# A change to a kernel

A Trainium2 kernel in Tile. Each change is traced through the code before it is run; then its result is given, and at the end why.

## The inputs

From the reference program:

~~~python
D_MODEL = 2048
BATCH = 1
SEQ = 512
DEPTH = 1
MEM_LEN = 256
ML_HEADS = 4
ML_QK = 256
ML_V = 512
ML_CHUNK = 64
CONV_W = 4
ML_QK_W = ML_HEADS * ML_QK
ML_V_W = ML_HEADS * ML_V
FOX_HEADS = 16
FOX_HD = 128
FOX_W = FOX_HEADS * FOX_HD
Q_BLOCK = 128
X_HEADS = 4
X_HD = D_MODEL // X_HEADS
PEER_HEADS = 8
N_KEYS = 128
N_EXPERTS = N_KEYS * N_KEYS
PEER_DK = 256
PEER_TOPK = 16
PEER_TOK_BLOCK = 128
LN_EPS = 1e-5
DN_ALPHA = (2 * DEPTH) ** 0.25
DN_BETA = (8 * DEPTH) ** -0.25
SPLIT_SIZES = (ML_QK_W, ML_QK_W, ML_V_W, ML_V_W, ML_HEADS, ML_HEADS,
               FOX_W, FOX_W, FOX_W, FOX_HEADS, D_MODEL, D_MODEL)
IN_PROJ_W = sum(SPLIT_SIZES)
kernel_name = 'hybrid_mlstm_fox_peer_deepnorm'
F32 = jnp.float32
_drawn_inputs = setup_inputs
def setup_inputs(seed: int = 0) -> dict:
    key = jax.random.key(seed)
    ks = jax.random.split(key, 24)
    nrm = lambda k, shape, s: jax.random.normal(k, shape, F32) * s
    dinv = D_MODEL ** -0.5
    gate_b = jnp.stack([nrm(ks[5], (DEPTH, ML_HEADS), 0.1),
                        jnp.linspace(3.0, 6.0, ML_HEADS)[None, :] + nrm(ks[6], (DEPTH, ML_HEADS), 0.1)], axis=1)
    return {
        'x': jax.random.normal(ks[0], (BATCH, SEQ, D_MODEL), F32),
        'mem': jax.random.normal(ks[1], (BATCH, MEM_LEN, D_MODEL), F32),
        'w_in': nrm(ks[2], (DEPTH, D_MODEL, IN_PROJ_W), dinv),
        'ml_conv_w': nrm(ks[3], (DEPTH, CONV_W, 2 * ML_QK_W), CONV_W ** -0.5),
        'ml_conv_b': nrm(ks[4], (DEPTH, 2 * ML_QK_W), 0.02),
        'ml_gate_b': gate_b,
        'ml_norm_w': 1.0 + nrm(ks[7], (DEPTH, ML_V_W), 0.02),
        'fox_f_b': jnp.linspace(1.0, 4.0, FOX_HEADS)[None, :] + nrm(ks[8], (DEPTH, FOX_HEADS), 0.1),
        'w_branch_ml': nrm(ks[9], (DEPTH, ML_V_W, D_MODEL), ML_V_W ** -0.5 * DN_BETA),
        'w_branch_fox': nrm(ks[10], (DEPTH, FOX_W, D_MODEL), FOX_W ** -0.5 * DN_BETA),
        'w_out': nrm(ks[11], (DEPTH, D_MODEL, D_MODEL), dinv * DN_BETA),
        'w_xq': nrm(ks[12], (DEPTH, D_MODEL, D_MODEL), dinv),
        'w_xkv': nrm(ks[13], (DEPTH, D_MODEL, 2 * D_MODEL), dinv),
        'w_xo': nrm(ks[14], (DEPTH, D_MODEL, D_MODEL), dinv * DN_BETA),
        'peer_wq': nrm(ks[15], (DEPTH, D_MODEL, PEER_HEADS * PEER_DK), dinv),
        'peer_sub_keys': nrm(ks[16], (DEPTH, PEER_HEADS, 2, N_KEYS, PEER_DK // 2), (PEER_DK // 2) ** -0.5),
        'peer_u': nrm(ks[17], (DEPTH, N_EXPERTS, D_MODEL), dinv),
        'peer_v': nrm(ks[18], (DEPTH, N_EXPERTS, D_MODEL), DN_BETA * PEER_HEADS ** -0.5),
        'ln_w': 1.0 + nrm(ks[19], (DEPTH, 3, D_MODEL), 0.02),
        'ln_b': nrm(ks[20], (DEPTH, 3, D_MODEL), 0.02),
    }
def setup_inputs(seed=0):
    import zlib
    import numpy as np
    out = dict(_drawn_inputs(seed))
    spreads = {}
    factors = {'ml_conv_b': 8.0, 'ml_norm_w': 8.0}
    for name, (base, spread) in spreads.items():
        noise = np.random.default_rng([zlib.crc32(name.encode()), seed]).standard_normal(out[name].shape)
        drawn = base * np.exp(spread * noise) if base else spread * noise
        out[name] = __import__('jax').numpy.asarray(drawn.astype(out[name].dtype))
    for name, factor in factors.items():
        out[name] = (out[name] * factor).astype(out[name].dtype)
    return out
~~~

## The kernel

This version passes the check below. Parts that the changes do not touch are left out, as marked.

~~~python
import math
from contextlib import ExitStack
import numpy as np
import concourse.bass as bass
import concourse.tile as tile
from concourse import mybir
from concourse.masks import make_identity
F32 = mybir.dt.float32
F32R = mybir.dt.float32r
BF16 = mybir.dt.bfloat16
I32 = mybir.dt.int32
U32 = mybir.dt.uint32
# ... lines 13 to 15 left out
PSUM = bass.MemoryType.PSUM
DRAM = bass.MemoryType.DRAM
P = 128
S = 512
D = 2048
NK = D // P
MEM = 256
TB = S // P
# ... lines 24 to 27 left out
NDENSE = 384
# ... lines 29 to 33 left out
FQ, FK, FV, FF = 6152, 8200, 10248, 12296
GML, GFX = 12312, 14360
def build(tc, I, out, dbg=None):
    nc = tc.nc
    dbg = dbg or {}
# ... lines 39 to 58 stand in the diff
            return h, l
        def act_pair(tag):
            return pair(apool if tag == "A" else bpool, tag, [P, 512], 32)
        ident = cp.tile([P, P], F32, tag="ident", name="ident")
        make_identity(nc, ident)
        identb = cp.tile([P, P], BF16, tag="identb", name="identb")
        nc.vector.tensor_copy(identb, ident)
        caus = cp.tile([P, P], F32, tag="caus", name="caus")
        nc.gpsimd.memset(caus, 1.0)
        nc.gpsimd.affine_select(out=caus, in_=caus, pattern=[[1, P]], compare_op=ALU.is_ge,
                                fill=0.0, base=0, channel_multiplier=-1)
        maskb = cp.tile([P, P], BF16, tag="maskb", name="maskb")
        nc.gpsimd.memset(maskb, 0.0)
        nc.gpsimd.affine_select(out=maskb, in_=maskb, pattern=[[-1, P]], compare_op=ALU.is_ge,
                                fill=NEG, base=0, channel_multiplier=1)
        ones = cp.tile([P, 1], F32, tag="ones", name="ones")
        nc.vector.memset(ones, 1.0)
        def const_in(name, shape):
            t = cp.tile(shape, F32, tag=name, name="c_" + name)
            nc.gpsimd.dma_start(t, I[name])
            return t
        gbias = const_in("gate_b", [36, 2])
        convw = const_in("conv_w", [P, 16, 4])
        convb = const_in("conv_b", [P, 16])
# ... lines 83 to 109 stand in the diff
                    for s in range(4):
                        c = slice(kk * 512 + s * P, kk * 512 + (s + 1) * P)
                        mm3(banks[s][:, :n], wh[:, c], wl[:, c], xh, xl, k == 0, k == 15)
            for s in range(4):
                evac(s, banks[s])
        def group_as(src, X, nt, evac):
            banks = [mm_bank() for _ in range(nt)]
            for kt in range(8):
                wh, wl = load_w(src[kt])
                for kk in range(2):
                    k = 2 * kt + kk
                    xh, xl = X[k]
                    c = slice(kk * 512, (kk + 1) * 512)
                    for t in range(nt):
                        tt = slice(t * P, (t + 1) * P)
                        mm3(banks[t], xh[:, tt], xl[:, tt], wh[:, c], wl[:, c], k == 0, k == 15)
            for t in range(nt):
                evac(t, banks[t])
        def rstd(o, var, t):
            v, w = t[:, 0:1], t[:, 1:2]
            nc.vector.tensor_scalar(v, var, EPS, None, op0=ALU.add)
            nc.scalar.activation(w, v, AF.Ln)
            nc.scalar.activation(w, w, AF.Exp, scale=-0.5)
            nc.vector.tensor_mul(v, v, w)
            nc.vector.tensor_mul(v, v, w)
            nc.vector.tensor_scalar(v, v, -0.5, 1.5, op0=ALU.mult, op1=ALU.add)
            nc.vector.tensor_mul(o, v, w)
        sc_ml = dp.tile([4, S], F32, tag="sc_ml", name="sc_ml")
        sc_fx = dp.tile([16, S], F32, tag="sc_fx", name="sc_fx")
        cols = cp.tile([P, 2, TB, 4], F32, tag="cols", name="cols")
        X = []
# ... lines 141 to 147 stand in the diff
                    k = 2 * kt + kk
                    r = raw[:, kk * 512:(kk + 1) * 512]
                    xh, xl = act_pair("A")
                    split(xh, xl, r)
                    X.append((xh, xl))
                    nc.tensor.matmul(pa[:36, :], gw[:, k, 0:36], r, start=k == 0, stop=k == 15)
                    nc.tensor.matmul(pb[:36, :], gw[:, k, 36:72], r, start=k == 0, stop=k == 15)
            def gt(n):
                return gp.tile([36, S], F32, tag=n, name="g_" + n)
            z, a, e, u, F, gi, M, m = (gt(n) for n in ("z", "a", "e", "u", "F", "gi", "M", "m"))
            nc.scalar.activation(z, pa[:36, :], AF.Identity, bias=gbias[:, 0:1])
            nc.scalar.activation(gi[32:36], pb[32:36, :], AF.Identity, bias=gbias[32:36, 1:2])
            nc.vector.scalar_tensor_tensor(a, z, -1.0, z, op0=ALU.mult, op1=ALU.max)
            nc.scalar.activation(e, a, AF.Exp, scale=-1.0)
            nc.vector.tensor_scalar(u, e, 1.0, None, op0=ALU.add)
            nc.scalar.activation(a, u, AF.Ln)
            nc.vector.scalar_tensor_tensor(e, u, 1.0, e, op0=ALU.subtract, op1=ALU.subtract)
# ... lines 165 to 167 left out
            nc.vector.scalar_tensor_tensor(z, z, 0.0, a, op0=ALU.min, op1=ALU.subtract)
# ... lines 169 to 175 left out
            nc.vector.tensor_scalar(M[s4], M[s4], -1.0, None, op0=ALU.mult)
            nc.vector.tensor_scalar(F, F, -1.0, None, op0=ALU.mult)
            nc.gpsimd.dma_start(sc_ml, M[s4])
            nc.gpsimd.dma_start(sc_fx, F[0:16])
            pt = sm_bank()
            for tb in range(TB):
                for w, src in enumerate((gi, m)):
                    o = (w * TB + tb) * 4
                    nc.tensor.transpose(pt[:, o:o + 4], src[s4, tb * P:(tb + 1) * P], ident[s4, 32:36])
# ... lines 185 to 188 left out
        wi = I["w_in"]
        hT = []
        mg = dp.tile([16, P, S], F32, tag="mg", name="mg")
        with tc.tile_pool(name="ml", bufs=1, reuse_waits="tile") as mp:
            def mt(tag, bufs, shape=(P, 512)):
                return mp.tile(list(shape), F32, tag=tag, bufs=bufs, name=nm(tag))
            for h in range(ML_H):
# ... lines 196 to 212 stand in the diff
                    nc.scalar.activation(ot[t], b, AF.Sigmoid)
                group_ws(wi[3 * h], X, S, ev_qk)
                group_as(wi[3 * h + 1], X, TB, ev_v)
                nM = mt("nM", 1)
                nc.gpsimd.dma_start(nM, sc_ml[h].partition_broadcast(P))
                pts = []
                for sb in range(TB):
                    n = S - sb * P
                    bank = sm_bank()
                    for c in range(2):
                        nc.tensor.matmul(bank[:, :n], qk[2 + c][:, sb * P:(sb + 1) * P], qk[c][:, sb * P:],
                                         start=c == 0, stop=c == 1)
                    pt = mt("pt", 4)
                    nc.vector.tensor_scalar(pt[:, :n], nM[:, sb * P:], cols[:, 0, sb, h:h + 1], 0.0,
                                            op0=ALU.add, op1=ALU.min)
                    nc.scalar.activation(pt[:, :n], pt[:, :n], AF.Exp)
                    nc.vector.tensor_mul(pt[:, :P], pt[:, :P], caus)
                    nc.vector.scalar_tensor_tensor(pt[:, :n], bank[:, :n], ML_DK ** -0.5, pt[:, :n],
                                                   op0=ALU.mult, op1=ALU.mult)
                    pts.append(pt)
# ... lines 233 to 242 left out
                for tb in range(TB):
# ... lines 244 to 247 left out
                    st = mp.tile([P, 16], F32, tag="st", bufs=4, name=nm("st"))
# ... lines 249 to 286 left out
        with tc.tile_pool(name="fx", bufs=1, reuse_waits="tile") as fp:
            def ft(tag, bufs, shape=(P, 512)):
                return fp.tile(list(shape), F32, tag=tag, bufs=bufs, name=nm(tag))
            def fox_head(h, qT, kT, vts, off):
                nF = ft("nF", 2)
                nc.gpsimd.dma_start(nF, sc_fx[h].partition_broadcast(P))
                pr = []
                for qb in range(TB):
# ... lines 295 to 299 left out
                    st = fp.tile([P, 4], F32, tag="st", bufs=8, name=nm("fst"))
# ... lines 301 to 328 left out
            for qd in range(4):
                qs, ks, vs = {}, {}, {}
                def ev_q(s, b, qs=qs):
# ... lines 332 to 344 left out
            for g in range(4):
                def ev_g(s, b):
                    t = ft("c", 17)
                    nc.scalar.activation(t, b, AF.Sigmoid)
                    sgf.append(t)
                group_ws(wi[28 + g], X, S, ev_g)
            G = []
            for g in range(4):
                def ev_b(s, b, g=g):
# ... lines 354 to 359 left out
                    split(a, b2, t)
                    G.append((a, b2))
                    if "merged" in dbg:
                        nc.sync.dma_start(dbg["merged"][g * 4 + s], t)
# ... lines 364 to 371 stand in the diff
            def res_tile(pool, tag, bufs):
                return pool.tile([P, 512], F32, tag=tag, bufs=bufs, name=nm("res"))
            def residual(src, X, W, alloc):
                r = [[None] * 4 for _ in range(TB)]
                sts = [xp.tile([P, 32], F32, tag="st", bufs=8, name=nm("rst")) for _ in range(TB)]
                for g in range(4):
                    def ev(t, b, g=g):
                        xr = xt("row", 2)
                        nc.gpsimd.dma_start(xr, src(t, g))
                        r[t][g] = alloc()
                        nc.vector.scalar_tensor_tensor(r[t][g], xr, ALPHA, b, op0=ALU.mult, op1=ALU.add)
                        nc.vector.bn_stats(sts[t][:, 6 * g:6 * g + 6], r[t][g])
                    group_as(W[g], X, TB, ev)
                return r, sts
            def norm(r, sts, i, dst):
                for t in range(TB):
                    st = sts[t]
                    nc.vector.bn_aggr(st[:, 24:26], st[:, 0:24])
                    rstd(st[:, 26:27], st[:, 25:26], st[:, 28:30])
                    for g in range(4):
                        nc.vector.tensor_scalar(r[t][g], r[t][g], st[:, 24:25], st[:, 26:27],
                                                op0=ALU.subtract, op1=ALU.mult)
                o = []
                for c in range(NK):
                    bank = sm_bank()
                    for t in range(TB):
                        nc.tensor.transpose(bank[:, t * P:(t + 1) * P], r[t][c // 4][:, (c % 4) * P:(c % 4 + 1) * P],
# ... lines 399 to 406 stand in the diff
                    w, bb = xt("row", 2), xt("row", 2)
# ... lines 408 to 420 stand in the diff
                nc.sync.dma_start(raw[:, :512], I["memT"][kt])
                a, b = act_pair("B")
# ... lines 423 to 428 stand in the diff
                kTs.append(kt2)
                def ev_k(s, b, kt2=kt2):
                    nc.vector.tensor_copy(kt2[s // 2][:, (s % 2) * MEM:(s % 2 + 1) * MEM], b[:, :MEM])
                group_ws(I["w_xkv"][g], MT, MEM, ev_k)
            for g in range(4):
                v2 = []
                vts.append(v2)
                def ev_v(t, b, v2=v2):
                    v2.append(xt("c", 16))
                    nc.scalar.copy(v2[t], b)
                group_as(I["w_xkv"][4 + g], MT, 2, ev_v)
            O = []
            for h in range(X_H):
                q = []
                def ev_q(s, b, q=q):
# ... lines 444 to 467 stand in the diff
                    for m in range(2):
                        nc.tensor.matmul(bank, vts[h][m][:, c * P:(c + 1) * P], pT[m], start=m == 0, stop=m == 1)
                    a, b = act_pair("A" if h == 3 else "B")
# ... lines 471 to 477 stand in the diff
            nc.sync.dma_start(dbg["x1"], x1d)
            nc.sync.dma_start(dbg["x2"], x2d)
# ... lines 480 to 490 stand in the diff
        ioti = pp.tile([P, P], I32, tag="ioti", name="ioti")
        nc.gpsimd.iota(ioti, pattern=[[1, P]], base=0, channel_multiplier=0)
        nc.vector.tensor_copy(iota, ioti)
        sel = {n: [pp.tile([P, P], F32, tag=f"{n}{t}", name=f"sel_{n}{t}") for t in range(TB)]
               for n in ("i0", "i1", "g")}
        tk = ExitStack()
        tp = tk.enter_context(tc.tile_pool(name="topk", bufs=1, reuse_waits="tile"))
        keysT = tp.tile([P, 16, P], F32, tag="keysT", name="keysT")
        nc.gpsimd.dma_start(keysT, I["keysT"])
        def top16(vals, n, v, ix):
            nc.vector.max(out=v[:, 0:8], in_=vals)
            nc.vector.max_index(out=ix[:, 0:8], in_max=v[:, 0:8], in_values=vals)
            m = tp.tile([P, 256], F32, tag="rep", bufs=2, name=nm("rep"))
            nc.vector.match_replace(out=m[:, :n], in_to_replace=v[:, 0:8], in_values=vals, imm_value=-3.4e38)
            nc.vector.max(out=v[:, 8:16], in_=m[:, :n])
            nc.vector.max_index(out=ix[:, 8:16], in_max=v[:, 8:16], in_values=m[:, :n])
        def select(t, h0, bank):
            def w(tag, shape, dt=F32):
                return tp.tile([P] + list(shape), dt, tag=tag, bufs=2, name=nm(tag))
            v, ix = w("v", [4, 16]), w("ix", [4, 16], U32)
            for j in range(4):
                top16(bank[:, j * P:(j + 1) * P], P, v[:, j], ix[:, j])
            ixf = w("ixf", [4, 16])
            nc.vector.tensor_copy(ixf, ix)
            cand = w("cand", [2, 16, 16])
# ... lines 516 to 522 stand in the diff
                top16(cand[:, j].rearrange("p a b -> p (a b)"), 256, b[:, j], pos[:, j])
            pi = w("pi", [2, 2, 16], U32)
            nc.vector.tensor_scalar(pi[:, 0], pos, 4, None, op0=ALU.logical_shift_right)
# ... lines 526 to 537 stand in the diff
            nc.vector.tensor_tensor(e, b, b[:, :, 0:1].to_broadcast([P, 2, 16]), op=ALU.subtract)
            nc.scalar.activation(e, e, AF.Exp)
            nc.vector.tensor_reduce(out=sm, in_=e, axis=AX.X, op=ALU.add)
            nc.vector.reciprocal(sm, sm)
            nc.vector.tensor_tensor(sel["g"][t][:, sl].rearrange("p (h k) -> p h k", h=2), e,
                                    sm.unsqueeze(2).to_broadcast([P, 2, 16]), op=ALU.mult)
        for g in range(4):
            qT = []
            def ev_q(s, b, qT=qT):
# ... lines 547 to 566 stand in the diff
        selT = {n: gp.tile([P, NDENSE], F32, tag=n + "T", name=n + "T") for n in ("i0", "i1", "g")}
        for t in range(NT):
            bank = o_bank()
            for j, n in enumerate(("i0", "i1", "g")):
                nc.tensor.transpose(bank[:, j * P:(j + 1) * P], sel[n][t], ident)
# ... lines 572 to 594 stand in the diff
                                       op0=ALU.mult, op1=ALU.add)
        nc.vector.tensor_copy(ei, ef)
        nc.vector.tensor_copy(gg, sel["g"][TB - 1])
        if "ei" in dbg:
            nc.sync.dma_start(dbg["ei"], ei)
            nc.sync.dma_start(dbg["gg"], gg)
            nc.sync.dma_start(dbg["gd"], gd)
        pre.close()
        if dbg.get("stop") == 4:
            return
# ... lines 605 to 668 stand in the diff
                a, b = hs[c]
                for t in range(NT):
                    tt = slice(t * P, (t + 1) * P)
                    for g in range(2):
# ... lines 673 to 713 stand in the diff
    return np.ascontiguousarray(w).reshape(n, 8, P, 1024)
def _cols(v):
    v = v.reshape(v.shape[:-1] + (16, P))
    return np.ascontiguousarray(np.moveaxis(v, -1, 0))
def layout(a):
# ... lines 719 to 725 left out
    pieces.append(w[:, GML:GML + D])
    for q in range(4):
        pieces += [w[:, c + 512 * q:c + 512 * q + 512] for c in (FQ, FK, FV)]
    pieces.append(w[:, GFX:GFX + D])
    r["w_in"] = _groups(np.concatenate(pieces, 1))
    gw = np.zeros((D, 72), np.float32)
# ... lines 732 to 735 left out
    gb = np.zeros((36, 2), np.float32)
# ... lines 737 to 743 left out
    r["ln_wT"] = _cols(a["ln_w"][0])
    r["ln_bT"] = _cols(a["ln_b"][0])
    for n, k in (("w_br_ml", "w_branch_ml"), ("w_br_fx", "w_branch_fox"), ("w_out", "w_out"), ("w_xq", "w_xq"),
                 ("w_xkv", "w_xkv"), ("w_xo", "w_xo"), ("peer_wq", "peer_wq")):
# ... lines 748 to 750 left out
    u = a["peer_u"][0]
    r["peer_u"], r["peer_v"] = u, a["peer_v"][0]
    r["uT"] = np.ascontiguousarray(u.reshape(P, P, 2, 8, P).transpose(0, 2, 4, 3, 1)).reshape(P, 2, P, 1024)
    r["ln_w"], r["ln_b"] = a["ln_w"][0], a["ln_b"][0]
    r["memT"] = np.ascontiguousarray(a["mem"][0].T.reshape(8, 2, P, MEM).transpose(0, 2, 1, 3)).reshape(8, P, 2 * MEM)
    return r
def kernel(**inputs):
    import concourse.bacc as bacc
    from concourse.bass_utils import run_bass_kernel_spmd
    nc = bacc.Bacc("TRN2", target_bir_lowering=False, num_devices=1)
    arrays, I = {}, {}
    for name, a in layout({n: np.asarray(v) for n, v in inputs.items()}).items():
# ... lines 763 to 769 stand in the diff
~~~

## The check

Each version is built for the chip and then run in the instruction-level simulator with its race detector on. The run must end, and the outputs must be finite and agree with the reference within bounds. A version can fail by a data race, a semaphore race, a deadlock, NaN or inf, wrong values, a read of memory that it has not written, or a refusal by the build. The simulator fills memory that was never written with NaN and refuses most reads of bytes that still belong to an earlier tile. Tile gives a tile its slot at its first write; tiles of one tag take their slots in the order in which the code first writes them, while other ready work may be reordered; a deadlock over slots is found when the kernel is built.

## Change 1, to the kernel above

~~~diff
--- before.py
+++ after.py
@@ -39,20 +39,22 @@
     with ExitStack() as ctx:
         cp = ctx.enter_context(tc.tile_pool(name="const", bufs=1))
         dp = ctx.enter_context(tc.tile_pool(name="scratch", bufs=1, space=DRAM))
-        ps_ctx = ctx.enter_context(ExitStack())
-        ps = ps_ctx.enter_context(tc.tile_pool(name="ps", bufs=1, space=PSUM))
+        ps = ctx.enter_context(tc.tile_pool(name="ps", bufs=1, space=PSUM))
         wp = ctx.enter_context(tc.tile_pool(name="w", bufs=1))
         apool = ctx.enter_context(tc.tile_pool(name="acts_a", bufs=1))
         phase_a = ctx.enter_context(ExitStack())
         bpool = phase_a.enter_context(tc.tile_pool(name="acts_b", bufs=1))
-        cnt = [0]
+        cnt, turn = [0], [0]
         def nm(s):
             cnt[0] += 1
             return f"{s}_{cnt[0]}"
         def mm_bank():
             return ps.tile([P, 512], F32, tag="mm", bufs=5, name=nm("mm"))
         def sm_bank():
-            return ps.tile([P, 512], F32, tag="sm", bufs=3, name=nm("sm"))
+            turn[0] = (turn[0] + 1) % 3
+            if turn[0] == 2:
+                return ps.tile([P, 512], F32, tag="s1", bufs=1, name=nm("sm"))
+            return ps.tile([P, 512], F32, tag="s2", bufs=2, name=nm("sm"))
         def pair(pool, tag, shape, bufs):
             h = pool.tile(shape, F32R, tag=tag, bufs=bufs, name=nm(tag + "h"))
             l = pool.tile(shape, F32R, tag=tag, bufs=bufs, name=nm(tag + "l"))
@@ -83,27 +85,31 @@
         normw = const_in("norm_w", [P, 16])
         lnwT = const_in("ln_wT", [P, 3, 16])
         lnbT = const_in("ln_bT", [P, 3, 16])
-        def split(hi, lo, src):
+        def split(hi, lo, src, pool=False):
             nc.scalar.copy(hi, src)
-            nc.vector.tensor_sub(lo, src, hi.bitcast(F32))
+            if pool:
+                nc.gpsimd.scalar_tensor_tensor(lo, src, 1.0, hi.bitcast(F32), op0=ALU.mult, op1=ALU.subtract)
+                return None
+            return nc.vector.tensor_sub(lo, src, hi.bitcast(F32))
         def load_raw(src):
             raw = wp.tile([P, 1024], F32, tag="raw", bufs=3, name=nm("raw"))
             nc.sync.dma_start(raw, src)
             return raw
-        def load_w(src):
+        def load_w(src, pool=False):
             raw = load_raw(src)
             hi = wp.tile([P, 1024], F32R, tag="whi", bufs=2, name=nm("whi"))
             lo = wp.tile([P, 1024], F32R, tag="wlo", bufs=2, name=nm("wlo"))
-            split(hi, lo, raw)
+            split(hi, lo, raw, pool)
             return hi, lo
         def mm3(o, wh, wl, xh, xl, first, last):
-            nc.tensor.matmul(o, wh, xh, start=first, stop=False)
+            i = nc.tensor.matmul(o, wh, xh, start=first, stop=False)
             nc.tensor.matmul(o, wh, xl, start=False, stop=False)
             nc.tensor.matmul(o, wl, xh, start=False, stop=last)
-        def group_ws(src, X, n, evac):
+            return i
+        def group_ws(src, X, n, evac, pool=False):
             banks = [mm_bank() for _ in range(4)]
             for kt in range(8):
-                wh, wl = load_w(src[kt])
+                wh, wl = load_w(src[kt], pool and kt % 2 == 1)
                 for kk in range(2):
                     k = 2 * kt + kk
                     xh, xl = X[k]
@@ -141,7 +147,7 @@
         with tc.tile_pool(name="gates", bufs=1, reuse_waits="tile") as gp:
             gw = gp.tile([P, 16, 72], F32, tag="gw", name="gw")
             nc.scalar.dma_start(gw, I["gate_w"])
-            pa, pb = sm_bank(), sm_bank()
+            pa, pb = mm_bank(), mm_bank()
             for kt in range(8):
                 raw = load_raw(I["xT"][kt])
                 for kk in range(2):
@@ -196,17 +202,21 @@
                 qk = {}
                 def ev_qk(s, b, h=h, qk=qk):
                     j = (h * 2 + s) if s < 2 else (8 + h * 2 + s - 2)
-                    t = mt("pre", 2)
-                    nc.scalar.activation(t, b, AF.Identity, scale=convw[:, j, 3:4], bias=convb[:, j:j + 1])
+                    t = mt("pre", 4)
+                    if s % 2:
+                        nc.scalar.copy(t, b)
+                    else:
+                        nc.vector.tensor_copy(t, b)
+                    q = mt("qk", 6)
+                    nc.vector.tensor_scalar(q, t, convw[:, j, 3:4], convb[:, j:j + 1], op0=ALU.mult, op1=ALU.add)
                     for d in (1, 2, 3):
-                        nc.vector.scalar_tensor_tensor(t[:, d:], b[:, :S - d], convw[:, j, 3 - d:4 - d], t[:, d:],
+                        nc.vector.scalar_tensor_tensor(q[:, d:], t[:, :S - d], convw[:, j, 3 - d:4 - d], q[:, d:],
                                                        op0=ALU.mult, op1=ALU.add)
-                    q = mt("qk", 6)
-                    nc.scalar.activation(q, t, AF.Silu)
+                    nc.scalar.activation(q, q, AF.Silu)
                     qk[s] = q
                 vt, ot = {}, {}
                 def ev_v(t, b, vt=vt):
-                    vt[t] = mt("v", 6)
+                    vt[t] = mt("v", 5)
                     nc.vector.tensor_copy(vt[t], b)
                 def ev_o(t, b, ot=ot):
                     ot[t] = mt("o", 4)
@@ -364,8 +374,8 @@
                 group_ws(I["w_br_fx"][g], yT, S, ev_b)
         if dbg.get("stop") == 2:
             return
-        x1d = dp.tile([TB, 4, P, 512], F32, tag="x1d", name="x1d")
-        x2d = dp.tile([TB, 4, P, 512], F32, tag="x2d", name="x2d")
+        x1d = dp.tile([TB, P, 4, 512], F32, tag="x1d", name="x1d")
+        x2d = dp.tile([TB, P, 4, 512], F32, tag="x2d", name="x2d")
         with tc.tile_pool(name="xa", bufs=1, reuse_waits="tile") as xp:
             def xt(tag, bufs, n=512):
                 return xp.tile([P, n], F32, tag=tag, bufs=bufs, name=nm(tag))
@@ -399,8 +409,11 @@
                                             ident)
                     a, b = act_pair("A")
                     w, bb = lnwT[:, i, c:c + 1], lnbT[:, i, c:c + 1]
-                    f = xt("pT", 4)
-                    nc.vector.tensor_scalar(f, bank, w, bb, op0=ALU.mult, op1=ALU.add)
+                    f = xt("pT", 3)
+                    if c % 2:
+                        nc.scalar.activation(f, bank, AF.Identity, scale=w, bias=bb)
+                    else:
+                        nc.vector.tensor_scalar(f, bank, w, bb, op0=ALU.mult, op1=ALU.add)
                     split(a, b, f)
                     o.append((a, b))
                 for g in range(4):
@@ -408,13 +421,10 @@
                     nc.gpsimd.dma_start(w, I["ln_w"][i, g * 512:(g + 1) * 512].partition_broadcast(P))
                     nc.gpsimd.dma_start(bb, I["ln_b"][i, g * 512:(g + 1) * 512].partition_broadcast(P))
                     for t in range(TB):
-                        nc.vector.tensor_mul(r[t][g], r[t][g], w)
-                        nc.vector.tensor_add(r[t][g], r[t][g], bb)
-                        nc.gpsimd.dma_start(dst[t, g], r[t][g])
+                        nc.gpsimd.scalar_tensor_tensor(r[t][g], r[t][g], 1.0, w, op0=ALU.mult, op1=ALU.mult)
+                        nc.gpsimd.scalar_tensor_tensor(r[t][g], r[t][g], 1.0, bb, op0=ALU.mult, op1=ALU.add)
+                        nc.gpsimd.dma_start(dst[t, :, g], r[t][g])
                 return o
-            r, sts = residual(lambda t, g: I["x"][t * P:(t + 1) * P, g * 512:(g + 1) * 512], G, I["w_out"],
-                              lambda: res_tile(bpool, "B", 32))
-            X1 = norm(r, sts, 0, x1d)
             MT = []
             for kt in range(8):
                 raw = wp.tile([P, 1024], F32, tag="raw", bufs=3, name=nm("raw"))
@@ -423,6 +433,9 @@
                 split(a, b, raw[:, :512])
                 for kk in range(2):
                     MT.append((a[:, kk * MEM:(kk + 1) * MEM], b[:, kk * MEM:(kk + 1) * MEM]))
+            r, sts = residual(lambda t, g: I["x"][t * P:(t + 1) * P, g * 512:(g + 1) * 512], G, I["w_out"],
+                              lambda: res_tile(bpool, "B", 32))
+            X1 = norm(r, sts, 0, x1d)
             kTs, vts = [], []
             for g in range(4):
                 kt2 = [xt("c", 16), xt("c", 16)]
@@ -444,24 +457,26 @@
                     q.append(res_tile(bpool, "B", 32))
                     nc.scalar.activation(q[s], b, AF.Copy, scale=X_D ** -0.5)
                 group_ws(I["w_xq"][h], X1, S, ev_q)
-                tbank = [sm_bank(), sm_bank()]
+                pr = []
                 for qb in range(TB):
                     bank = sm_bank()
                     for c in range(4):
                         nc.tensor.matmul(bank[:, :MEM], q[c][:, qb * P:(qb + 1) * P],
                                          kTs[h][c // 2][:, (c % 2) * MEM:(c % 2 + 1) * MEM], start=c == 0, stop=c == 3)
                     st = xp.tile([P, 4], F32, tag="xst", bufs=4, name=nm("xst"))
-                    p = xt("p", 3, MEM)
+                    p = xt("p", 5, MEM)
                     nc.vector.tensor_reduce(out=st[:, 0:1], in_=bank[:, :MEM], axis=AX.X, op=ALU.max, negate=True)
                     nc.scalar.activation(p, bank[:, :MEM], AF.Exp, bias=st[:, 0:1], accum_out=st[:, 1:2])
                     nc.vector.reciprocal(st[:, 2:3], st[:, 1:2])
                     nc.vector.tensor_scalar(p, p, st[:, 2:3], None, op0=ALU.mult)
-                    for m in range(2):
-                        nc.tensor.transpose(tbank[m][:, qb * P:(qb + 1) * P], p[:, m * P:(m + 1) * P], ident)
+                    pr.append(p)
                 pT = []
                 for m in range(2):
-                    t = xt("pT", 4)
-                    nc.vector.tensor_copy(t, tbank[m])
+                    bank = sm_bank()
+                    for qb in range(TB):
+                        nc.tensor.transpose(bank[:, qb * P:(qb + 1) * P], pr[qb][:, m * P:(m + 1) * P], ident)
+                    t = xt("pT", 3)
+                    nc.vector.tensor_copy(t, bank)
                     pT.append(t)
                 for c in range(4):
                     bank = sm_bank()
@@ -471,7 +486,7 @@
                     nc.scalar.copy(a, bank)
                     nc.vector.tensor_sub(b, bank, a.bitcast(F32))
                     O.append((a, b))
-            r, sts = residual(lambda t, g: x1d[t, g], O, I["w_xo"], lambda: res_tile(xp, "c", 16))
+            r, sts = residual(lambda t, g: x1d[t, :, g], O, I["w_xo"], lambda: res_tile(xp, "c", 16))
             X2 = norm(r, sts, 1, x2d)
         phase_a.close()
         if "x1" in dbg:
@@ -480,11 +495,12 @@
         if dbg.get("stop") == 3:
             return
         NC_ = PKEYS
-        gd = dp.tile([NC_, P, NDENSE], F32, tag="gd", name="gd")
+        gd = dp.tile([NDENSE // 64, P, NC_, 64], F32, tag="gd", name="gd")
         keep = ctx.enter_context(tc.tile_pool(name="keep", bufs=1, reuse_waits="tile"))
         ei = keep.tile([P, P], I32, tag="ei", name="ei")
         gg = keep.tile([P, P], F32, tag="gg", name="gg")
         gap = ctx.enter_context(tc.tile_pool(name="gap", bufs=1, reuse_waits="tile"))
+        gad = dp.tile([NC_, P, NDENSE], F32, tag="gad", name="gad")
         pre = ExitStack()
         pp = pre.enter_context(tc.tile_pool(name="pre", bufs=1, reuse_waits="tile"))
         iota = pp.tile([P, P], F32, tag="iota", name="iota")
@@ -516,7 +532,7 @@
             vv = v.rearrange("p (h q) k -> p h q k", q=2)
             ii = ixf.rearrange("p (h q) k -> p h q k", q=2)
             full = [P, 2, 16, 16]
-            nc.vector.tensor_tensor(cand, vv[:, :, 0].unsqueeze(3).to_broadcast(full),
+            nc.gpsimd.tensor_tensor(cand, vv[:, :, 0].unsqueeze(3).to_broadcast(full),
                                     vv[:, :, 1].unsqueeze(2).to_broadcast(full), op=ALU.add)
             b, pos = w("b", [2, 16]), w("pos", [2, 16], U32)
             for j in range(2):
@@ -526,12 +542,15 @@
             nc.vector.tensor_scalar(pi[:, 1], pos, 15, None, op0=ALU.bitwise_and)
             pf = w("pf", [2, 2, 16])
             nc.vector.tensor_copy(pf, pi)
-            it = iota[:, 0:16].unsqueeze(1).unsqueeze(1).to_broadcast(full)
+            it = iota[:, 0:16].unsqueeze(1).to_broadcast([P, 32, 16])
             sl = slice(h0 * 16, h0 * 16 + 32)
             for q, n in ((0, "i0"), (1, "i1")):
                 eq = w("eq", [2, 16, 16])
-                nc.vector.tensor_tensor(eq, pf[:, q].unsqueeze(3).to_broadcast(full), it, op=ALU.is_equal)
-                nc.vector.tensor_mul(eq, eq, ii[:, :, q].unsqueeze(2).to_broadcast(full))
+                nc.gpsimd.scalar_tensor_tensor(
+                    eq.rearrange("p h k a -> p (h k) a"),
+                    pf[:, q].rearrange("p h k -> p (h k)").unsqueeze(2).to_broadcast([P, 32, 16]), 0.0, it,
+                    op0=ALU.add, op1=ALU.is_equal)
+                nc.gpsimd.tensor_mul(eq, eq, ii[:, :, q].unsqueeze(2).to_broadcast(full))
                 nc.vector.tensor_reduce(out=sel[n][t][:, sl].rearrange("p (h k) -> p h k", h=2), in_=eq,
                                         axis=AX.X, op=ALU.add)
             e, sm = w("e", [2, 16]), w("s", [2])
@@ -547,20 +566,22 @@
                 t = tp.tile([P, 512], F32, tag="qT", bufs=6, name=nm("qT"))
                 nc.scalar.copy(t, b)
                 qT.append(t)
-            group_ws(I["peer_wq"][g], X2, S, ev_q)
+            group_ws(I["peer_wq"][g], X2, S, ev_q, pool=g > 0)
             for t in range(TB):
                 bank = sm_bank()
                 for j in range(4):
                     nc.tensor.matmul(bank[:, j * P:(j + 1) * P], qT[j][:, t * P:(t + 1) * P], keysT[:, 4 * g + j, :],
                                      start=True, stop=True)
-                select(t, 2 * g, bank)
+                sc = tp.tile([P, 512], F32, tag="sc", bufs=4, name=nm("sc"))
+                nc.scalar.copy(sc, bank)
+                select(t, 2 * g, sc)
         tk.close()
-        ps_ctx.close()
-        ps = ctx.enter_context(tc.tile_pool(name="ps_b", bufs=1, space=PSUM, reuse_waits="tile"))
         def a_bank():
-            return ps.tile([P, 512], F32, tag="a", bufs=2, name=nm("pa"))
-        def o_bank():
-            return ps.tile([P, 512], F32, tag="o", bufs=6, name=nm("po"))
+            return ps.tile([P, 512], F32, tag="s2", bufs=2, name=nm("pa"))
+        def o_bank(i=0):
+            if i == 5:
+                return ps.tile([P, 512], F32, tag="s1", bufs=1, name=nm("po"))
+            return ps.tile([P, 512], F32, tag="mm", bufs=5, name=nm("po"))
         NT = NDENSE // P
         gs = ExitStack()
         gp = gs.enter_context(tc.tile_pool(name="gbuild", bufs=1, reuse_waits="tile"))
@@ -572,23 +593,24 @@
             for j, n in enumerate(("i0", "i1", "g")):
                 nc.vector.tensor_copy(selT[n][:, t * P:(t + 1) * P], bank[:, j * P:(j + 1) * P])
             for half in range(2):
-                stage = gp.tile([P, NC_, 64], F32, tag="stage", bufs=2, name=nm("stage"))
+                stage = [gp.tile([P, 64, 64], F32, tag="stage", bufs=3, name=nm("stage")) for _ in range(2)]
                 for q in range(16):
                     bank = o_bank()
+                    ta = t * P + half * 64 + q * 4
+                    o1 = gp.tile([P, 4, P], F32, tag="o1", bufs=2, name=nm("o1"))
+                    nc.gpsimd.scalar_tensor_tensor(
+                        o1, iota.unsqueeze(1).to_broadcast([P, 4, P]), 0.0,
+                        selT["i1"][:, ta:ta + 4].unsqueeze(2).to_broadcast([P, 4, P]), op0=ALU.add, op1=ALU.is_equal)
                     for u in range(4):
-                        tt = t * P + half * 64 + q * 4 + u
                         o0 = gp.tile([P, P], F32, tag="o0", bufs=4, name=nm("o0"))
-                        o1 = gp.tile([P, P], F32, tag="o1", bufs=4, name=nm("o1"))
-                        nc.vector.tensor_scalar(o0, iota, selT["i0"][:, tt:tt + 1], selT["g"][:, tt:tt + 1],
-                                                op0=ALU.is_equal, op1=ALU.mult)
-                        nc.vector.tensor_scalar(o1, iota, selT["i1"][:, tt:tt + 1], None, op0=ALU.is_equal)
-                        nc.tensor.matmul(bank[:, u * P:(u + 1) * P], o1, o0, start=True, stop=True)
-                    nc.scalar.copy(stage[:, :, q * 4:q * 4 + 4].rearrange("p c t -> p t c"),
-                                   bank.rearrange("p (t c) -> p t c", t=4))
-                t0 = t * P + half * 64
-                for q in range(4):
-                    cq = slice(q * 32, (q + 1) * 32)
-                    nc.gpsimd.dma_start(gd[cq, :, t0:t0 + 64].rearrange("c p t -> p c t"), stage[:, cq, :])
+                        nc.vector.tensor_scalar(o0, iota, selT["i0"][:, ta + u:ta + u + 1],
+                                                selT["g"][:, ta + u:ta + u + 1], op0=ALU.is_equal, op1=ALU.mult)
+                        built = nc.tensor.matmul(bank[:, u * P:(u + 1) * P], o1[:, u], o0, start=True, stop=True)
+                    for ch in range(2):
+                        nc.scalar.copy(stage[ch][:, :, q * 4:q * 4 + 4].rearrange("p c t -> p t c"),
+                                       bank.rearrange("p (t c) -> p t c", t=4)[:, :, ch * 64:ch * 64 + 64])
+                for ch in range(2):
+                    nc.scalar.dma_start(gd[2 * t + half, :, ch * 64:ch * 64 + 64, :], stage[ch])
         gs.close()
         ef = pp.tile([P, P], F32, tag="ef", name="ef")
         nc.vector.scalar_tensor_tensor(ef, sel["i0"][TB - 1], float(PKEYS), sel["i1"][TB - 1],
@@ -605,64 +627,78 @@
         mn = ctx.enter_context(tc.tile_pool(name="main", bufs=1, reuse_waits="tile"))
         acc = [mn.tile([P, D], F32, tag=f"acc{t}", name=f"acc{t}") for t in range(TB)]
         x2l = mn.tile([P, D], F32, tag="x2l", name="x2l")
-        for t in range(TB):
-            for g in range(4):
-                nc.gpsimd.dma_start(acc[t][:, g * 512:(g + 1) * 512], x2d[t, g])
-        for g in range(4):
-            nc.gpsimd.dma_start(x2l[:, g * 512:(g + 1) * 512], x2d[TB - 1, g])
+        for o, t in [(acc[t], t) for t in range(TB)] + [(x2l, TB - 1)]:
+            nc.sync.dma_start(o, x2d[t].rearrange("p g c -> p (g c)"))
         for t in range(TB):
             nc.scalar.mul(acc[t], acc[t], ALPHA)
-        LOOK = 8
+        LOOK = 32
+        HELD = 4
+        GA = 4
         J = 4
         GB = 8
-        gas, hs = {}, {}
+        gas, hs, paced, gates = {}, {}, {}, [None]
         dots = {}
         def stage_a(c):
             bank = a_bank()
             for kt in range(2):
-                uh, ul = load_w(I["uT"][c, kt])
+                uh, ul = load_w(I["uT"][c, kt], pool=c < LOOK - HELD)
                 for kk in range(8):
                     k = kt * 8 + kk
                     sl = slice(kk * P, (kk + 1) * P)
                     xh, xl = X2[k]
-                    mm3(bank[:, :NDENSE], uh[:, sl], ul[:, sl], xh[:, :NDENSE], xl[:, :NDENSE], k == 0, k == 15)
-            ga = gap.tile([P, NDENSE], F32, tag="ga", bufs=LOOK, name=nm("ga"))
+                    i = mm3(bank[:, :NDENSE], uh[:, sl], ul[:, sl], xh[:, :NDENSE], xl[:, :NDENSE], k == 0, k == 15)
+                    if k == 0 and LOOK - HELD <= c < LOOK:
+                        tc.add_manual_dep(i.ins, built.ins.name, mybir.DependencyInfo(
+                            mybir.DependencyClass.NoSync, mybir.DependencyReason.DATA), reason="held")
+            ga = gap.tile([P, NDENSE], F32, tag="ga", bufs=GA, name=nm("ga"))
             nc.scalar.activation(ga, bank[:, :NDENSE], AF.Gelu)
-            gas[c] = ga
+            if c in spilled:
+                nc.scalar.dma_start(gad[c], ga)
+            else:
+                gas[c] = ga
         def stage_h(c):
-            gt = mn.tile([P, NDENSE], F32, tag="G", bufs=2, name=nm("G"))
-            nc.sync.dma_start(gt, gd[c])
-            ga = gas.pop(c)
-            nc.vector.tensor_mul(ga, ga, gt)
+            if c % 2 == 0:
+                gt = mn.tile([P, NDENSE // 64, 2, 64], F32, tag="G", bufs=2, name=nm("G"))
+                nc.sync.dma_start(gt, gd[:, :, c:c + 2, :].rearrange("b p c t -> p b c t"))
+                gates[0] = gt
+            if c in spilled:
+                ga = mn.tile([P, NDENSE], F32, tag="gb", bufs=2, name=nm("gb"))
+                nc.sync.dma_start(ga, gad[c])
+            else:
+                ga = gas.pop(c)
+            gv = ga.rearrange("p (b t) -> p b t", t=64)
+            nc.vector.tensor_mul(gv, gv, gates[0][:, :, c % 2])
             a, b = pair(gap, "hp", [P, NDENSE], 10)
-            split(a, b, ga)
+            paced[c] = split(a, b, ga)
             hs[c] = (a, b)
-        def gather(table, k):
+        def gather(table, k, c):
             rows = mn.tile([P, D], F32, tag="rows", bufs=2, name=nm("rows"))
-            nc.gpsimd.indirect_dma_start(out=rows, out_offset=None, in_=I[table],
+            i = nc.gpsimd.indirect_dma_start(out=rows, out_offset=None, in_=I[table],
                                          in_offset=bass.IndirectOffsetOnAxis(ap=ei[:, k:k + 1], axis=0))
+            tc.add_manual_dep(i.ins, paced[c].ins.name, mybir.DependencyInfo(
+                mybir.DependencyClass.Sync, mybir.DependencyReason.DATA), reason="pace")
             return rows
-        def gather_u(k):
+        def gather_u(k, c):
             if k % GB == 0:
                 dots[k // GB] = mn.tile([P, 2 * GB], F32, tag="dots", bufs=3, name=nm("dots"))
             d = dots[k // GB]
-            rows = gather("peer_u", k)
+            rows = gather("peer_u", k, c)
             nc.vector.scalar_tensor_tensor(rows, rows, 1.0, x2l, op0=ALU.mult, op1=ALU.mult,
                                            accum_out=d[:, k % GB:k % GB + 1])
             if k % GB == GB - 1:
                 nc.scalar.activation(d[:, GB:], d[:, :GB], AF.Gelu)
                 nc.vector.tensor_mul(d[:, GB:], d[:, GB:], gg[:, k - GB + 1:k + 1])
-        def gather_v(k):
+        def gather_v(k, c):
             d = dots[k // GB]
-            rows = gather("peer_v", k)
+            rows = gather("peer_v", k, c)
             nc.vector.scalar_tensor_tensor(acc[TB - 1], rows, d[:, GB + k % GB:GB + k % GB + 1], acc[TB - 1],
                                            op0=ALU.mult, op1=ALU.add)
         def stage_o(c0, dh, fill):
-            banks = [[o_bank() for _ in range(2)] for _ in range(NT)]
+            banks = [[o_bank(2 * t + g) for g in range(2)] for t in range(NT)]
             for j in range(J):
                 c = c0 + j
                 raw = load_raw(I["peer_v"][c * P:(c + 1) * P, dh * 1024:(dh + 1) * 1024])
-                vh, vl = pair(mn, "v", [P, 1024], 6)
+                vh, vl = pair(gap, "v", [P, 1024], 6)
                 split(vh, vl, raw)
                 if dh == 0:
                     stage_h(c)
@@ -673,41 +709,59 @@
                         gs = slice(g * 512, (g + 1) * 512)
                         mm3(banks[t][g], a[:, tt], b[:, tt], vh[:, gs], vl[:, gs], j == 0, j == J - 1)
                 fill(dh * J + j)
+            last = c0 + J == NC_
+            if last and dh == 0:
+                fin_load()
+                fin_stats(TB - 1, range(4))
+                fin(TB - 1)
             for t in range(NT):
                 for g in range(2):
                     o = acc[t][:, dh * 1024 + g * 512:dh * 1024 + (g + 1) * 512]
                     nc.vector.tensor_add(o, o, banks[t][g])
-        for c in range(J):
-            stage_a(c)
+                if last:
+                    fin_stats(t, range(2 * dh, 2 * dh + 2))
+                    if dh:
+                        fin(t)
+        lw, fst = [], {}
+        def fin_load():
+            for n in ("ln_w", "ln_b"):
+                t = mn.tile([P, D], F32, tag="rows", bufs=2, name=nm("lw"))
+                nc.gpsimd.dma_start(t, I[n][2].partition_broadcast(P))
+                lw.append(t)
+        def fin_stats(t, gs):
+            if t not in fst:
+                fst[t] = mn.tile([P, 32], F32, tag="fst", bufs=4, name=nm("fst"))
+            for g in gs:
+                nc.vector.bn_stats(fst[t][:, 6 * g:6 * g + 6], acc[t][:, g * 512:(g + 1) * 512])
+        def fin(t):
+            st = fst[t]
+            nc.vector.bn_aggr(st[:, 24:26], st[:, 0:24])
+            rstd(st[:, 26:27], st[:, 25:26], st[:, 28:30])
+            for q, eng in ((0, nc.vector), (1, nc.gpsimd)):
+                sl = slice(q * 1024, (q + 1) * 1024)
+                a = acc[t][:, sl]
+                eng.scalar_tensor_tensor(a, a, st[:, 24:25], lw[0][:, sl], op0=ALU.subtract, op1=ALU.mult)
+                eng.scalar_tensor_tensor(a, a, st[:, 26:27], lw[1][:, sl], op0=ALU.mult, op1=ALU.add)
+                nc.sync.dma_start(out[t * P:(t + 1) * P, sl], a)
+        ahead = [min(NC_, LOOK + -(-c * (NC_ - LOOK) // (NC_ - J))) for c in range(NC_)]
+        spilled = {a for c in range(NC_) for a in range(ahead[c - 1] if c else 0, ahead[c]) if a - c >= GA - 1}
+        for a in range(ahead[0]):
+            stage_a(a)
+        jobs, pace = [], [0]
+        for k in range(NC_ + GB):
+            jobs += [(gather_u, k)] * (k < NC_) + [(gather_v, k - GB)] * (k >= GB)
         for c0 in range(0, NC_, J):
             def fill(i, c0=c0):
                 if i % 2:
-                    k = c0 + i // 2
-                    gather_u(k)
-                    if k >= GB:
-                        gather_v(k - GB)
-                    if k + J < NC_:
-                        stage_a(k + J)
+                    c = c0 + i // 2
+                    while pace[0] < len(jobs) and pace[0] * (NC_ - 6) <= c * len(jobs):
+                        f, k = jobs[pace[0]]
+                        f(k, min(c, c0 + J - 1))
+                        pace[0] += 1
+                    for a in range(ahead[c], ahead[c + 1] if c + 1 < NC_ else NC_):
+                        stage_a(a)
             for dh in range(2):
                 stage_o(c0, dh, fill)
-        for k in range(NC_ - GB, NC_):
-            gather_v(k)
-        lw = [mn.tile([P, 1024], F32, tag="v", bufs=6, name=nm("lw")) for _ in range(4)]
-        for j, n in enumerate(("ln_w", "ln_b")):
-            for q in range(2):
-                nc.gpsimd.dma_start(lw[2 * j + q], I[n][2, q * 1024:(q + 1) * 1024].partition_broadcast(P))
-        for t in range(TB):
-            st = mn.tile([P, 32], F32, tag="fst", bufs=4, name=nm("fst"))
-            for g in range(4):
-                nc.vector.bn_stats(st[:, 6 * g:6 * g + 6], acc[t][:, g * 512:(g + 1) * 512])
-            nc.vector.bn_aggr(st[:, 24:26], st[:, 0:24])
-            rstd(st[:, 26:27], st[:, 25:26], st[:, 28:30])
-            for q in range(2):
-                a = acc[t][:, q * 1024:(q + 1) * 1024]
-                nc.vector.tensor_scalar(a, a, st[:, 24:25], st[:, 26:27], op0=ALU.subtract, op1=ALU.mult)
-                nc.vector.tensor_mul(a, a, lw[q])
-                nc.vector.tensor_add(a, a, lw[2 + q])
-                nc.sync.dma_start(out[t * P:(t + 1) * P, q * 1024:(q + 1) * 1024], a)
 def _groups(w):
     n = w.shape[1] // 512
     w = w.reshape(8, 2, P, n, 512).transpose(3, 0, 2, 1, 4)
@@ -763,7 +817,7 @@
         arrays["in_" + name] = a = np.ascontiguousarray(a)
         I[name] = nc.dram_tensor("in_" + name, a.shape, mybir.dt.from_np(a.dtype), kind="ExternalInput").ap()
     out = nc.dram_tensor("out", (S, D), F32, kind="ExternalOutput").ap()
-    with tile.TileContext(nc) as tc:
+    with tile.TileContext(nc, schedule_with_timeline_sim=True) as tc:
         build(tc, I, out)
     r = run_bass_kernel_spmd(nc, [arrays], core_ids=[0])
     return r.results[0]["out"].reshape(1, S, D)
~~~

### Trace

1. Hunks in order.
 - PSUM: one pool `ps`; `sm` (3 bufs) becomes `s1` (1) and `s2` (2) by `turn`.
 - `split`/`load_w`/`group_ws` gain a GpSimd path; `mm3` returns its first matmul. Gate banks `pa, pb` come from `mm`.
 - Convolution: `pre` 4, `v` 5, evacuation first, SiLU in place.
 - `x1d`, `x2d` become `[TB, P, 4, 512]`. `norm` alternates ScalarE/VectorE (`pT` 3) and scales on GpSimd. `MT` moves ahead of the residual.
 - Cross attention keeps four `p` tiles (bufs 5) and transposes afterwards.
 - `gd` becomes `[6, P, 128, 64]`; `gad` is new. `select` works from an SBUF copy `sc`, partly on GpSimd.
 - The gate build uses `stage` pairs (3 bufs) and batched `o1`.
 - Main loop: `LOOK` 32, `ga` 4 with spills, paired gate loads, paced gathers, `v` in `gap`, final norm folded into the last block, scheduler flag.

2. PSUM count: `mm` 5 + `s1` 1 + `s2` 2 = 8 banks, the chip's eight. In `stage_o`, indices 2t+g run 0..5: 0 to 4 take `mm`, 5 takes `s1`. `a_bank` takes `s2` only, so `fill` inside a block never asks for an accumulating bank. The next half-block's banks wait for `tensor_add(o, o, banks[t][g])`, which depends only on earlier work. No cycle.

3. Does the rotation of `sm_bank` strand a held bank? The turns give s2, s1, s2, s2, s1, s2. A holder of `s1` that asked for three more banks would block itself. The old `tbank` pair was held over four more banks; the diff removes it, and each printed user now evacuates its bank before the third following one needs it. `pa` and `pb`, held through 16 k steps, are in `mm`. The fox and part of the mLSTM bodies are left out, so their holds cannot be confirmed.

4. Convolution. `t` holds all 512 columns of `b`; `q` is fully written by `tensor_scalar`, then `q[:, d:] += t[:, :S-d]*w`, d = 1..3. The same sum as before; SiLU in place is elementwise. `v` needs 4 live per head of 5.

5. mLSTM space. Visible: `pre` 8 KiB, `qk` 12, `v` 10, `o` 8, `nM` 2, `pt` 8 = 49152 B, plus `st` 256 = 49408. Below it: constants 2496, `w` 28672, acts A and B 131072 = 162240. Sum 211648 against about 208 KiB. That leaves about 1,200 B for tags on lines left out; the pool grew 2048 B net. It fits on printed lines, with an unseen remainder.

6. `MT` before the residual: does tag B overflow? `MT` takes 8 pairs = 16 slots, `r` takes 16; total 32, the buffer count. The old holders are released by earlier work. Then q and O reuse slots freed by `norm` and by the k/v projections, both earlier in code. Tag A for h == 3 takes X1 slots, whose last readers are that head's query projections. Closed.

7. `norm`: `r`, `w`, `bb` are all SBUF, so GpSimd may touch them; the Trainium skill's PSUM page bars GpSimd only from PSUM. `f` reads the bank on ScalarE or VectorE. `dst[t, :, g]` is `[P, 512]`, and `x1d[t, :, g]` reads the same region. `x2d[t].rearrange("p g c -> p (g c)")` gives 2048 columns in order. In `xa`, `pT` loses 2048 B and the 1 KiB `p` gains two: no growth. `p` has 4 live of 5, `pT` 2 of 3.

8. Top-k. `sc` is SBUF, so later operands stay legal. `eq` reshaped to `[P,32,16]`, `pf[:, q]` flattened over (h k) and `it` agree; (pf + 0) == iota is the old test. `cand` keeps its operands.

9. Gate build. `o1[:, u]` is `[slot, i1]`, `o0` is `[slot, i0]`, so the bank is `[i1, (u, i0)]`. The copy puts i0 in 64ch..64ch+63 into `stage[ch][:, c, 4q+u]`; q = 0..15 fills 64 tokens. The write `gd[2*t + half, :, ch*64:ch*64+64, :]` covers blocks 0..5 and both halves of i0: every byte. With three slots, the second half's `stage[1]` waits for the first half's DMA, issued earlier. The read `gd[:, :, c:c+2, :]` as p b c t matches `[P,6,2,64]`, and token b*64+t matches `gv`.

10. Space after phase A. `gap`: `ga` 6144 + `hp` 15360 + `v` 24576 = 46080. Base: 2496 + 28672 + 65536 + `keep` 1024 + 46080 = 143808. Gate build: `pre` 7680 (`ef` included), `stage` 49152, `selT` 4608, `o1` 4096, `o0` 2048 = 67584; total 211392. Main: `acc` 32768, `x2l` 8192, `G` 6144, `gb` 3072, `rows` 16384, `dots` 192, `fst` 512 = 67264; total 211072. Both are below about 212,800. Top-k, about 41 KiB plus `pre`, is smaller.

11. Lookahead. `ahead[0]` = 32; `ahead[c]` = 32 + ceil(96c/124): 33 at 1, 127 at 122, 128 at 123. For c = 0, chunks with a ≥ 3 spill; later a − c is at least 4 (127 at 123), so only 0, 1, 2 stay in `gas`. Do these three starve `ga`? There are four slots; spilled chunks pass through the fourth, freed when the `gad[c]` DMA lands. The read in `stage_h(c)` follows its write in code, on a Tile DRAM tile, so it is ordered. `spilled` is bound before the first `stage_a` call.

12. Does the "held" edge make a cycle? Chunks 28..31 have their first matmul tied to `built`, the last gate-build matmul, earlier in code on TensorE. That build needs nothing from `stage_a`. Closed.

13. Pacing. `fill` acts at i = 1, 3, 5, 7 with c = c0..c0+3. At i = 1 `stage_h(c0)` has run (j = 0); at i = 3 `stage_h(c0+1)` has; by i = 5 all four have. So `paced[c]` exists, and since `stage_h` leaves `pool` false, it is the VectorE instruction rather than None. The 256 jobs: job 255 needs 255·122 = 31110 ≤ 256c, c = 122. All gathers are traced in block 120. u(7) precedes v(0) at k = 8; `dots` groups overlap by at most two of three slots.

14. Final norm. In block 124, after dh = 0, `fin_load` takes both `rows` slots after the last gather's reader. `fin(3)` uses `acc[3]`, which no dense bank updates as `NT` is 3. For t = 0..2, stats 0,1 follow dh = 0 and 2,3 follow dh = 1, before `bn_aggr` over 24 columns. `fst` has four tiles of four slots. (a − mean)·w then ·rstd + b equals the old formula; the halves are disjoint, on two engines. Each of 512 rows and 2048 columns of `out` is stored.

15. Forecast. No printed fault survives. The riskiest new access is the `gad` reload with only one circulating `ga` slot, closed by `if a - c >= GA - 1` leaving three resident chunks and by DRAM-tile tracking. The remaining risk is the mLSTM space and unseen `sm_bank` holds. A pass is forecast.

Verdict before the run: it passes the check (chance of passing: 77 in 100).

### Result

The version was refused by the build.

~~~text
ValueError: I-13701: Engine Pool is invalid for TensorScalarPtr instruction. Must be DVE. A scalar_tensor_tensor runs only on the Vector engine (DVE), and the compiler refuses the program. Use nc.vector.scalar_tensor_tensor
  line 821, in kernel: build(tc, I, out)
  line 438, in build: X1 = norm(r, sts, 0, x1d)
  line 424, in norm: nc.gpsimd.scalar_tensor_tensor(r[t][g], r[t][g], 1.0, w, op0=ALU.mult, op1=ALU.mult)
~~~

## Trying a fix

The message refuses `scalar_tensor_tensor` on Pool: it lowers to TensorScalarPtr, which must be on DVE. The refused call is the first of two in `norm`, which multiplies `r[t][g]` by `w`; the change moved that scaling from VectorE. Step 7 tested only operand memory, not the instruction's engine. The same slip stands in `split`, the `eq` comparison of `select`, the gate build's `o1`, and the `nc.gpsimd` half of `fin`. A repair needs a legal form at each. In `split` and `norm` the scalar is the identity 1.0, so a Pool `tensor_tensor` gives the same result, as already used for `cand`. The comparisons go to VectorE. In `fin`, VectorE applies the per-partition mean and rstd, and each half's engine keeps the weight and bias.

~~~diff
--- before.py
+++ after.py
@@ -89,5 +89,5 @@
             nc.scalar.copy(hi, src)
             if pool:
-                nc.gpsimd.scalar_tensor_tensor(lo, src, 1.0, hi.bitcast(F32), op0=ALU.mult, op1=ALU.subtract)
+                nc.gpsimd.tensor_tensor(lo, src, hi.bitcast(F32), op=ALU.subtract)
                 return None
             return nc.vector.tensor_sub(lo, src, hi.bitcast(F32))
@@ -422,6 +422,6 @@
                     nc.gpsimd.dma_start(bb, I["ln_b"][i, g * 512:(g + 1) * 512].partition_broadcast(P))
                     for t in range(TB):
-                        nc.gpsimd.scalar_tensor_tensor(r[t][g], r[t][g], 1.0, w, op0=ALU.mult, op1=ALU.mult)
-                        nc.gpsimd.scalar_tensor_tensor(r[t][g], r[t][g], 1.0, bb, op0=ALU.mult, op1=ALU.add)
+                        nc.gpsimd.tensor_tensor(r[t][g], r[t][g], w, op=ALU.mult)
+                        nc.gpsimd.tensor_tensor(r[t][g], r[t][g], bb, op=ALU.add)
                         nc.gpsimd.dma_start(dst[t, :, g], r[t][g])
                 return o
@@ -547,5 +547,5 @@
             for q, n in ((0, "i0"), (1, "i1")):
                 eq = w("eq", [2, 16, 16])
-                nc.gpsimd.scalar_tensor_tensor(
+                nc.vector.scalar_tensor_tensor(
                     eq.rearrange("p h k a -> p (h k) a"),
                     pf[:, q].rearrange("p h k -> p (h k)").unsqueeze(2).to_broadcast([P, 32, 16]), 0.0, it,
@@ -599,5 +599,5 @@
                     ta = t * P + half * 64 + q * 4
                     o1 = gp.tile([P, 4, P], F32, tag="o1", bufs=2, name=nm("o1"))
-                    nc.gpsimd.scalar_tensor_tensor(
+                    nc.vector.scalar_tensor_tensor(
                         o1, iota.unsqueeze(1).to_broadcast([P, 4, P]), 0.0,
                         selT["i1"][:, ta:ta + 4].unsqueeze(2).to_broadcast([P, 4, P]), op0=ALU.add, op1=ALU.is_equal)
@@ -741,6 +741,7 @@
                 sl = slice(q * 1024, (q + 1) * 1024)
                 a = acc[t][:, sl]
-                eng.scalar_tensor_tensor(a, a, st[:, 24:25], lw[0][:, sl], op0=ALU.subtract, op1=ALU.mult)
-                eng.scalar_tensor_tensor(a, a, st[:, 26:27], lw[1][:, sl], op0=ALU.mult, op1=ALU.add)
+                nc.vector.tensor_scalar(a, a, st[:, 24:25], st[:, 26:27], op0=ALU.subtract, op1=ALU.mult)
+                eng.tensor_tensor(a, a, lw[0][:, sl], op=ALU.mult)
+                eng.tensor_tensor(a, a, lw[1][:, sl], op=ALU.add)
                 nc.sync.dma_start(out[t * P:(t + 1) * P, sl], a)
         ahead = [min(NC_, LOOK + -(-c * (NC_ - LOOK) // (NC_ - J))) for c in range(NC_)]
~~~

No printed `scalar_tensor_tensor` is left on Pool. Shapes, tiles and buffer counts are unchanged, so the space totals stand, and `fin` computes the version's earlier formula. The refusal came in the first `norm`, so nothing after it was built: the F32R output of the Pool subtraction, the `held` and `pace` edges, and slot order under the new scheduler flag are still untested. The operands of all Pool forms lie in SBUF. A pass is more likely than not. Chance of passing: 72 in 100.

The patched version passed the check.

The run confirms that the five mended places together build and pass; it proves no hunk alone, and the patched version was not run on a chip. The patch cures the fault for the check. It gives up GpSimd for the `eq` and `o1` comparisons and for the mean and rstd step in the second half of `fin`, whose first half now takes three VectorE instructions where the change had two. The subtraction, the multiplies and the additions stay on GpSimd.

## Why change 1 failed

Whether an engine may issue an instruction is a rule of its own, apart from the shape and memory of the operands. For `scalar_tensor_tensor` the build's message supplies it: only VectorE may run it. Before the change, each printed call of it was on `nc.vector`, and the lines that the change moved stood there too, as `tensor_sub`, `tensor_mul`, `tensor_add`, `tensor_tensor` and `tensor_scalar`.

On a chip. The build refuses this version, so no program exists and nothing reaches a chip.

The trace in hindsight. Step 7 went wrong in what it took for enough: "`r`, `w`, `bb` are all SBUF, so GpSimd may touch them" holds for the memory, but does not show that Pool can run the opcode. Step 8 repeated this with "`sc` is SBUF, so later operands stay legal" and compared only shapes and arithmetic for `eq`. Step 9 checked the layout of `o1` without naming its engine, and step 14 passed over `eng` with "on two engines". The pool branch of `split` was listed in step 1 and touched in step 13 only for its return value, never for its opcode. Step 15's "No printed fault survives" was therefore false, and the risks that it named were not the one that stopped the build.

The printed code gave a warning: every printed `scalar_tensor_tensor` of the earlier kernel is on `nc.vector`, while the change puts the opcode on `nc.gpsimd` in five places. That pattern was reason to doubt the move, though the rule itself stands in the message.

The space sums of steps 5 and 10 recount correctly, and the patched version leaves its tiles and buffer counts as they were. "All gathers are traced in block 120" in step 13 should read that the last ones are; the earlier jobs go out in earlier blocks.

To carry over. When a change moves work from VectorE to GpSimd, check for each moved call that the opcode exists on that engine, apart from whether its operands lie in SBUF: here `scalar_tensor_tensor` is refused on Pool, while `tensor_tensor` with `ALU.mult`, `ALU.add` or `ALU.subtract` is accepted.
